# A change to a kernel

A Trainium2 kernel in Tile for eight cores. Each change is traced through the code before it is run; then its result is given, and at the end why.

## The inputs

From the reference program:

~~~python
D_MODEL = 2048
BATCH = 1
SEQ = 512
DEPTH = 1
CHUNK = 64
HEAD_DIM = 128
N_HEADS_SB = 8
N_HEADS_FOX = 8
W_SB = N_HEADS_SB * HEAD_DIM
W_FOX = N_HEADS_FOX * HEAD_DIM
MIX_WIDTH = W_SB + W_FOX
IN_COLS = 3 * W_SB + 3 * W_FOX + N_HEADS_FOX
D_FF = 4 * D_MODEL
Q_BLOCK = 128
EPS = 1e-6
kernel_name = "hybrid_stickbreaking_fox_block"
_drawn_inputs = setup_float32
def setup_float32(seed: int = 0) -> dict:
    key = jax.random.key(0)
    ks = jax.random.split(key, 12)
    f32 = jnp.float32
    x = jax.random.normal(ks[0], (BATCH, SEQ, D_MODEL), f32)
    g_attn = 1.0 + 0.05 * jax.random.normal(ks[1], (DEPTH, D_MODEL), f32)
    w_in = jax.random.normal(ks[2], (DEPTH, D_MODEL, IN_COLS), f32) * D_MODEL ** -0.5
    b_f = jax.random.uniform(ks[3], (DEPTH, N_HEADS_FOX), f32, 1.0, 4.0)
    g_out_sb = 1.0 + 0.05 * jax.random.normal(ks[4], (DEPTH, W_SB), f32)
    g_out_fox = 1.0 + 0.05 * jax.random.normal(ks[5], (DEPTH, W_FOX), f32)
    w_out = jax.random.normal(ks[6], (DEPTH, MIX_WIDTH, D_MODEL), f32) * MIX_WIDTH ** -0.5
    g_mlp = 1.0 + 0.05 * jax.random.normal(ks[7], (DEPTH, D_MODEL), f32)
    w_up = jax.random.normal(ks[8], (DEPTH, D_MODEL, D_FF), f32) * D_MODEL ** -0.5
    w_down = jax.random.normal(ks[9], (DEPTH, D_FF, D_MODEL), f32) * D_FF ** -0.5
    g_final = 1.0 + 0.05 * jax.random.normal(ks[10], (D_MODEL,), f32)
    return {"x": x, "g_attn": g_attn, "w_in": w_in, "b_f": b_f,
            "g_out_sb": g_out_sb, "g_out_fox": g_out_fox, "w_out": w_out,
            "g_mlp": g_mlp, "w_up": w_up, "w_down": w_down, "g_final": g_final}
def setup_float32(seed=0):
    import zlib
    import numpy as np
    out = dict(_drawn_inputs(seed))
    spreads = {}
    factors = {}
    for name, (base, spread) in spreads.items():
        noise = np.random.default_rng([zlib.crc32(name.encode()), seed]).standard_normal(out[name].shape)
        drawn = base * np.exp(spread * noise) if base else spread * noise
        out[name] = __import__('jax').numpy.asarray(drawn.astype(out[name].dtype))
    for name, factor in factors.items():
        out[name] = (out[name] * factor).astype(out[name].dtype)
    return out
def setup_inputs():
    return {k: jnp.asarray(v).astype(jnp.bfloat16) for k, v in setup_float32(0).items()}
~~~

## The kernel

This version passes the check below. Lines that stand in the diff are not repeated here, as marked.

~~~python
import numpy as np
from concourse import mybir, bass
BF = mybir.dt.bfloat16
F32 = mybir.dt.float32
ACT = mybir.ActivationFunctionType
OP = mybir.AluOpType
AX = mybir.AxisListType
EPS = 1e-6
SCALE = 128 ** -0.5
BIG = -1.0e30
def input_shard_spec():
    a = ("core_a", "core_b", "hbm")
    return {"w_up": (None, None, a), "w_down": (None, a, None)}
def kernel(tc, ins, outs):
    nc = tc.nc
    x, w_in, w_out = ins["x"], ins["w_in"], ins["w_out"]
    w_up, w_down = ins["w_up"], ins["w_down"]
# ... lines 18 to 27 stand in the diff
    with es:
        cp = es.enter_context(tc.sbuf_pool(name="cp", bufs=1))
        wp = es.enter_context(tc.sbuf_pool(name="wp", bufs=1))
        rp = es.enter_context(tc.sbuf_pool(name="rp", bufs=1))
        sp = es.enter_context(tc.sbuf_pool(name="sp", bufs=2))
        pp = es.enter_context(tc.psum_pool(name="pp", bufs=1))
        def ps(shape, dt=F32):
            return pp.tile(shape, dt, tag="mm", name="mm", bufs=3)
        def pz(shape, dt=F32):
            return pp.tile(shape, dt, tag="pz", name="pz", bufs=3)
        def pt_(shape, dt=F32):
            return pp.tile(shape, dt, tag="pt", name="pt", bufs=2)
        nc.scalar.preload_act_table_set("natural_log_exp_and_others")
        es.enter_context(tc.manual_schedule(engines={mybir.EngineType.PE,mybir.EngineType.DVE,mybir.EngineType.Activation}))
        early = tc.sbuf_pool(name="early", bufs=1)
        ep = early.__enter__()
        xt = []
        for i in range(4):
            xt.append(ep.tile([128, 2048], BF, name=f"x{i}"))
        def load_x(i):
            nc.sync.dma_start(out=xt[i][:], in_=x[0, i * 128:(i + 1) * 128, :])
        def load_w(dst, col, n=128):
            nc.sync.dma_start(
                out=dst,
                in_=w_in[0, :, bass.ds(sp_pid * n + col, n)].rearrange("(k p) c -> p k c", p=128))
        wq_s = ep.tile([128, 16, 128], BF, name="wq_s")
# ... lines 54 to 102 stand in the diff
        identf = cp.tile([128, 128], F32, name="identf")
        g.affine_select(out=identf[:], in_=onesf[:], pattern=[[-1, 128]], compare_op=OP.is_equal,
                        fill=0.0, base=0, channel_multiplier=1)
        epsb = cp.tile([128, 1], F32, name="epsb")
# ... lines 107 to 134 stand in the diff
        nc.vector.tensor_copy(gT[:], gp[:, 0:16])
        hT = [ep.tile([128, 16, 256], BF, name=f"hT{h}") for h in range(2)]
        def rstd_of(ss, n):
            lnv = sp.tile([128, 1], F32, tag="lnv", name="lnv", bufs=4)
            nc.scalar.activation(lnv[:], ss, ACT.Ln, bias=epsb[:], scale=1.0 / n)
            r = sp.tile([128, 1], F32, tag="rstd", name="rstd", bufs=4)
            nc.scalar.activation(r[:], lnv[:], ACT.Exp, scale=-0.5)
            return r
        rr = [None] * 4
        rb = cp.tile([128, 512], F32, name="rb")
        rbs = cp.tile([128, 512], F32, name="rbs")
        def norm_block(i):
            h, b = i // 2, i % 2
            for kq in range(2):
                tp = ps([128, 8, 128], BF)
                for k in range(8):
                    kk = kq * 8 + k
                    nc.tensor.transpose(tp[:, k, :], xt[i][:, kk * 128:(kk + 1) * 128], ident[:])
                nc.vector.tensor_tensor(
                    out=hT[h][:, kq * 8:(kq + 1) * 8, b * 128:(b + 1) * 128], in0=tp[:],
                    in1=gT[:, kq * 8:(kq + 1) * 8].unsqueeze(2).to_broadcast([128, 8, 128]), op=OP.mult)
            junk = sp.tile([128, 2048], BF, tag="part", name="part", bufs=2)
            ss = sp.tile([128, 1], F32, tag="ss", name="ss", bufs=4)
            nc.scalar.activation(junk[:], xt[i][:], ACT.Square, accum_out=ss[:])
            lnv = sp.tile([128, 1], F32, tag="lnv", name="lnv", bufs=4)
            nc.scalar.activation(lnv[:], ss[:], ACT.Ln, bias=epsb[:], scale=1.0 / 2048)
            r = cp.tile([128, 1], F32, name=f"rr{i}")
            nc.scalar.activation(r[:], lnv[:], ACT.Exp, scale=-0.5)
            rr[i] = r
        def norm_bcast(i):
            dg = sp.tile([128, 128], F32, tag="dg", name="dg")
            nc.vector.tensor_scalar(out=dg[:], in0=identf[:], scalar1=rr[i][:], scalar2=None, op0=OP.mult)
            p = pt_([128, 128])
# ... lines 168 to 178 stand in the diff
        kf = cp.tile([128, 512], BF, name="kf")
        vs = [cp.tile([128, 128], BF, name=f"vs{i}") for i in range(4)]
        vf = [cp.tile([128, 128], BF, name=f"vf{i}") for i in range(4)]
        fl = [cp.tile([128, 2], F32, name=f"fl{h}") for h in range(2)]
        def qkv_t(dst, w, h, sc, pre=None):
            p = ps([128, 256])
            for k in range(16):
                nc.tensor.matmul(p[:], lhsT=w[:, k, :], rhs=hT[h][:, k, :], start=(k == 0), stop=(k == 15))
            if pre is not None:
                for i in pre:
# ... lines 189 to 205 stand in the diff
            e = sp.tile([128, 2], F32, tag="g_e", name="g_e")
# ... lines 207 to 225 stand in the diff
            ss = sp.tile([128, 1], F32, tag="hss", name="hss", bufs=4)
            if rs is None:
                nc.scalar.activation(junk[:], o[:], ACT.Square, accum_out=ss[:])
            else:
                nc.scalar.activation(junk[:], o[:], ACT.Square, scale=rs[:], accum_out=ss[:])
            r = rstd_of(ss[:], 128.0)
            on = sp.tile([128, 128], BF, tag="on", name="on", bufs=4)
            if rs is None:
                nc.vector.tensor_scalar(out=on[:], in0=o[:], scalar1=r[:], scalar2=None, op0=OP.mult)
            else:
                nc.vector.tensor_scalar(out=on[:], in0=o[:], scalar1=r[:], scalar2=rs[:], op0=OP.mult, op1=OP.mult)
            yield
            tp = pt_([128, 128], BF)
            nc.tensor.transpose(tp[:], on[:], ident[:])
            nc.vector.tensor_scalar(out=mixT[i][:, head, :], in0=tp[:], scalar1=gT2[:, 16 + head:17 + head],
                                    scalar2=None, op0=OP.mult)
# ... lines 242 to 281 stand in the diff
                nc.scalar.activation(a[:], z[:], ACT.Exp)
                aT[jp] = a
            yield
            gens = []
            for b in range(2):
                i = 2 * h + b
                o = pt_([128, 128])
                for j in range(i + 1):
                    nc.tensor.matmul(o[:], lhsT=aT[j // 2][:, j % 2, b * 128:(b + 1) * 128], rhs=vs[j][:],
                                     start=(j == 0), stop=(j == i))
                gn = head_out(i, 0, o, None)
                next(gn)
                gens.append(gn)
            yield
            for gn in gens:
                fin_gen(gn)
        def fox(i):
# ... lines 299 to 308 stand in the diff
            p = sp.tile([128, 512], BF, tag="pf", name="pf")
            s = sp.tile([128, 1], F32, tag="psm", name="psm")
            nc.scalar.activation(p[:, 0:nk], z[:, 0:nk], ACT.Exp, bias=nm[:], accum_out=s[:])
            rs = sp.tile([128, 1], F32, tag="prs", name="prs")
            nc.vector.reciprocal(rs[:], s[:])
            yield
            tp = pt_([128, 4, 128], BF)
            for j in range(i + 1):
                nc.tensor.transpose(tp[:, j, :], p[:, j * 128:(j + 1) * 128], ident[:])
            pT = sp.tile([128, 4, 128], BF, tag="pT", name="pT")
            nc.vector.tensor_copy(pT[:, 0:i + 1, :], tp[:, 0:i + 1, :])
            yield
            o = pt_([128, 128])
            for j in range(i + 1):
                nc.tensor.matmul(o[:], lhsT=pT[:, j, :], rhs=vf[j][:], start=(j == 0), stop=(j == i))
            gn = head_out(i, 1, o, rs)
            next(gn)
            yield
            fin_gen(gn)
        def fin_gen(gn):
            for _ in gn:
# ... lines 330 to 337 stand in the diff
        def evac4(pt, banks):
            for c in range(4):
                if c % 2 == 0:
                    nc.scalar.activation(pt[:, c * 512:(c + 1) * 512], banks[c][:], ACT.Copy)
                else:
                    nc.vector.tensor_copy(pt[:, c * 512:(c + 1) * 512], banks[c][:])
        def outproj(cc, i):
            banks = []
            for c in range(4):
                p = ps([128, 512])
                for hd in range(2):
                    nc.tensor.matmul(p[:], lhsT=mixT[i][:, hd, :], rhs=wo[:, hd, c * 512:(c + 1) * 512],
                                     start=(hd == 0), stop=(hd == 1))
                banks.append(p)
# ... lines 352 to 394 stand in the diff
                for k in range(16):
                    nc.tensor.matmul(p[:], lhsT=wu[f // 2][:, k, (f % 2) * 128:(f % 2 + 1) * 128],
                                     rhs=hh[h][:, :, :, k, :], start=(k == 0), stop=(k == 15))
                r = sp.tile([128, 256], BF, tag="ur", name="ur", bufs=3)
                nc.scalar.activation(r[:], p[:], ACT.Relu)
                t = sp.tile([128, 256], BF, tag="u", name="u", bufs=12)
# ... lines 401 to 428 stand in the diff
                in_=fin[i][:])
# ... lines 430 to 512 stand in the diff
            u1 = []
            g1 = up(1, u1)
            e0, e1, e2, e3 = [final(cc, i, rcv2, fin) for i in range(4)]
# ... lines 516 to 527 stand in the diff
~~~

## The check

Each version is built for the chip and then run in the instruction-level simulator with its race detector on. The run must end, and the outputs must be finite and agree with the reference within bounds. A version can fail by a data race, a semaphore race, a deadlock, NaN or inf, wrong values, a read of memory that it has not written, or a refusal by the build. The simulator fills memory that was never written with NaN and refuses most reads of bytes that still belong to an earlier tile. Tile gives a tile its slot at its first write; tiles of one tag take their slots in the order in which the code first writes them, while other ready work may be reordered; a deadlock over slots is found when the kernel is built.

## Change 1, to the kernel above

~~~diff
--- before.py
+++ after.py
@@ -18,10 +18,9 @@
     out = outs[0]
     G8 = [list(range(8))]
     sp_pid = nc.sync.partition_id()
-    tab = np.zeros((128, 32), np.float32)
+    tab = np.zeros((128, 16), np.float32)
     for p in range(128):
         tab[p, p % 16] = 1.0
-        tab[p, 16 + p // 8] = 1.0
     tab_d = nc.inline_tensor(tab)
     from contextlib import ExitStack
     es = ExitStack()
@@ -54,49 +53,45 @@
         wk_s = ep.tile([128, 16, 128], BF, name="wk_s")
         wq_f = ep.tile([128, 16, 128], BF, name="wq_f")
         wk_f = ep.tile([128, 16, 128], BF, name="wk_f")
-        wv = ep.tile([128, 16, 257], BF, name="wv")
+        wvf = ep.tile([128, 16, 129], BF, name="wvf")
+        wvs = ep.tile([128, 16, 128], BF, name="wvs")
         load_x(0)
-        grow = cp.tile([34, 128], BF, name="grow")
+        grow = cp.tile([50, 128], BF, name="grow")
         nc.sync.dma_start(out=grow[0:16, :], in_=ins["g_attn"][0].rearrange("(k p) -> k p", p=128))
         load_x(1)
-        load_w(wq_s[:], 0)
+        load_w(wq_f[:], 3072)
         load_x(2)
         load_x(3)
-        load_w(wk_s[:], 1024)
+        load_w(wk_f[:], 4096)
         nc.sync.dma_start(out=grow[16:32, :], in_=ins["g_mlp"][0].rearrange("(k p) -> k p", p=128))
         nc.sync.dma_start(out=grow[32:33, :], in_=ins["g_out_sb"][0:1, bass.ds(sp_pid * 128, 128)])
         nc.sync.dma_start(out=grow[33:34, :], in_=ins["g_out_fox"][0:1, bass.ds(sp_pid * 128, 128)])
+        nc.sync.dma_start(out=grow[34:50, :], in_=ins["g_final"][:].rearrange("(k p) -> k p", p=128))
         bfr = cp.tile([128, 1], BF, name="bfr")
         nc.sync.dma_start(out=bfr[:], in_=ins["b_f"][0, bass.ds(sp_pid, 1)].partition_broadcast(128))
-        load_w(wq_f[:], 3072)
-        load_w(wk_f[:], 4096)
-        load_w(wv[:, :, 0:128], 2048)
-        load_w(wv[:, :, 128:256], 5120)
-        load_w(wv[:, :, 256:257], 6144, 1)
-        tabs = cp.tile([128, 32], F32, name="tabs")
+        load_w(wvf[:, :, 0:128], 5120)
+        load_w(wvf[:, :, 128:129], 6144, 1)
+        load_w(wq_s[:], 0)
+        load_w(wk_s[:], 1024)
+        load_w(wvs[:], 2048)
+        tabs = cp.tile([128, 16], F32, name="tabs")
         nc.sync.dma_start(out=tabs[:], in_=tab_d[:])
         wo = wp.tile([128, 2, 2048], BF, name="wo")
         nc.sync.dma_start(out=wo[:, 0, :], in_=w_out[0, bass.ds(sp_pid * 128, 128), :])
         nc.sync.dma_start(out=wo[:, 1, :], in_=w_out[0, bass.ds(sp_pid * 128 + 1024, 128), :])
-        xres = []
+        xr = cp.tile([64, 2048], BF, name="xr")
         for b in range(4):
-            t = cp.tile([128, 256], BF, name=f"xres{b}")
-            nc.sync.dma_start(out=t[:], in_=x[0, bass.ds(sp_pid * 16 + b * 128, 16), :]
-                              .rearrange("t (c d) -> (t c) d", c=8))
-            xres.append(t)
-        gfin = cp.tile([128, 256], BF, name="gfin")
-        nc.sync.dma_start(out=gfin[:], in_=ins["g_final"][:].rearrange("(c d) -> c d", c=8)
-                          .unsqueeze(0).to_broadcast([16, 8, 256]))
+            nc.sync.dma_start(out=xr[b * 16:(b + 1) * 16, :], in_=x[0, bass.ds(sp_pid * 16 + b * 128, 16), :])
         wu = []
         for c in range(4):
             t = wp.tile([128, 16, 256], BF, name=f"wu{c}")
             nc.sync.dma_start(out=t[:], in_=w_up[0, :, c * 256:(c + 1) * 256].rearrange("(k p) c -> p k c", p=128))
             wu.append(t)
         g = nc.gpsimd
-        ones = cp.tile([128, 512], BF, name="ones")
+        ones = cp.tile([128, 128], BF, name="ones")
         g.memset(ones[:], 1.0)
         ident = cp.tile([128, 128], BF, name="ident")
-        g.affine_select(out=ident[:], in_=ones[:, 0:128], pattern=[[-1, 128]], compare_op=OP.is_equal,
+        g.affine_select(out=ident[:], in_=ones[:], pattern=[[-1, 128]], compare_op=OP.is_equal,
                         fill=0.0, base=0, channel_multiplier=1)
         onesf = cp.tile([128, 128], F32, name="onesf")
         g.memset(onesf[:], 1.0)
@@ -107,28 +102,24 @@
         g.memset(epsb[:], EPS)
         zer = cp.tile([128, 512], BF, name="zer")
         g.memset(zer[:], 0.0)
-        nones = cp.tile([128, 512], BF, name="nones")
+        nones = cp.tile([128, 128], BF, name="nones")
         g.memset(nones[:], -1.0)
+        ntx = cp.tile([128, 128], BF, name="ntx")
+        g.affine_select(out=ntx[:], in_=nones[:], pattern=[[1, 128]], compare_op=OP.is_ge,
+                        fill=0.0, base=0, channel_multiplier=-1)
+        mq = cp.tile([128, 128], BF, name="mq")
+        g.affine_select(out=mq[:], in_=zer[:, 0:128], pattern=[[-1, 128]], compare_op=OP.is_ge,
+                        fill=BIG, base=0, channel_multiplier=1)
         negm = cp.tile([128, 2, 256], BF, name="negm")
         g.affine_select(out=negm[:], in_=zer[:].rearrange("p (a b) -> p a b", a=2), pattern=[[-128, 2], [1, 256]],
                         compare_op=OP.is_gt, fill=BIG, base=0, channel_multiplier=-1)
         ntri = cp.tile([128, 128], BF, name="ntri")
-        g.affine_select(out=ntri[:], in_=nones[:, 0:128], pattern=[[-1, 128]], compare_op=OP.is_ge,
+        g.affine_select(out=ntri[:], in_=nones[:], pattern=[[-1, 128]], compare_op=OP.is_ge,
                         fill=0.0, base=0, channel_multiplier=1)
-        ntx = cp.tile([128, 512], BF, name="ntx")
-        g.affine_select(out=ntx[:], in_=nones[:], pattern=[[1, 512]], compare_op=OP.is_ge,
-                        fill=0.0, base=0, channel_multiplier=-1)
-        mq = cp.tile([128, 128], BF, name="mq")
-        g.affine_select(out=mq[:], in_=zer[:, 0:128], pattern=[[-1, 128]], compare_op=OP.is_ge,
-                        fill=BIG, base=0, channel_multiplier=1)
-        sel = cp.tile([128, 8, 16, 8], BF, name="sel")
-        g.memset(sel[:], 0.0)
-        for c in range(8):
-            g.tensor_copy(sel[:, c, :, c], tabs[:, 0:16])
-        gsum = cp.tile([128, 16, 8], F32, name="gsum")
-        g.tensor_copy(gsum[:], tabs[:, 16:32].unsqueeze(2).to_broadcast([128, 16, 8]))
         bf32 = cp.tile([128, 1], F32, name="bf32")
         g.tensor_copy(bf32[:], bfr[:])
+        esel = cp.tile([128, 16], BF, name="esel")
+        g.tensor_copy(esel[:], tabs[:])
         gT = cp.tile([128, 16], F32, name="gT")
         gp = pt_([128, 64], BF)
         nc.tensor.transpose(gp[:, 0:16], grow[0:16, :], ident[0:16, 0:16])
@@ -168,11 +159,11 @@
             nc.tensor.matmul(p[:], lhsT=onesf[:], rhs=dg[:], start=True, stop=True)
             nc.vector.tensor_copy(rb[:, i * 128:(i + 1) * 128], p[:])
             nc.vector.tensor_scalar(out=rbs[:, i * 128:(i + 1) * 128], in0=p[:], scalar1=SCALE, scalar2=None, op0=OP.mult)
-        gT2 = cp.tile([128, 18], F32, name="gT2")
+        gT2 = cp.tile([128, 34], F32, name="gT2")
         def gains2():
             gp2 = pt_([128, 64], BF)
-            nc.tensor.transpose(gp2[:, 0:34], grow[:, :], ident[0:34, 0:34])
-            nc.vector.tensor_copy(gT2[:], gp2[:, 16:34])
+            nc.tensor.transpose(gp2[:, 0:50], grow[:, :], ident[0:50, 0:50])
+            nc.vector.tensor_copy(gT2[:], gp2[:, 16:50])
         qs = cp.tile([128, 512], BF, name="qs")
         ks = cp.tile([128, 512], BF, name="ks")
         qf = cp.tile([128, 512], BF, name="qf")
@@ -189,17 +180,21 @@
                     norm_bcast(i)
             nc.vector.tensor_tensor(out=dst[:, h * 256:(h + 1) * 256], in0=p[:],
                                     in1=(rbs if sc else rb)[:, h * 256:(h + 1) * 256], op=OP.mult)
-        def qkv_v(i):
+        def qkv_v(i, fox_side):
             h, b = i // 2, i % 2
-            p = ps([128, 257])
+            n = 129 if fox_side else 128
+            w = wvf if fox_side else wvs
+            p = ps([128, n])
             for k in range(16):
-                nc.tensor.matmul(p[:], lhsT=hT[h][:, k, b * 128:(b + 1) * 128], rhs=wv[:, k, :],
+                nc.tensor.matmul(p[:], lhsT=hT[h][:, k, b * 128:(b + 1) * 128], rhs=w[:, k, :],
                                  start=(k == 0), stop=(k == 15))
-            nc.vector.tensor_scalar(out=fl[h][:, b:b + 1], in0=p[:, 256:257], scalar1=rr[i][:], scalar2=bf32[:],
-                                    op0=OP.mult, op1=OP.add)
-            nc.vector.tensor_scalar(out=vs[i][:], in0=p[:, 0:128], scalar1=rr[i][:], scalar2=None, op0=OP.mult)
-            nc.scalar.activation(vf[i][:], p[:, 128:256], ACT.Copy, scale=rr[i][:])
-        lfb = {}
+            if fox_side:
+                nc.vector.tensor_scalar(out=fl[h][:, b:b + 1], in0=p[:, 128:129], scalar1=rr[i][:], scalar2=bf32[:],
+                                        op0=OP.mult, op1=OP.add)
+            nc.scalar.activation((vf if fox_side else vs)[i][:], p[:, 0:128], ACT.Copy, scale=rr[i][:])
+        lfs = []
+        dgh = cp.tile([128, 4, 128], BF, name="dgh")
+        dgl = cp.tile([128, 4, 128], BF, name="dgl")
         def gates(h):
             ab = sp.tile([128, 2], F32, tag="g_ab", name="g_ab")
             nc.scalar.activation(ab[:], fl[h][:], ACT.Abs)
@@ -207,19 +202,33 @@
             nc.scalar.activation(e[:], ab[:], ACT.Exp, scale=-1.0)
             l = sp.tile([128, 2], F32, tag="g_l", name="g_l")
             nc.scalar.activation(l[:], e[:], ACT.Ln, bias=1.0)
+            yield
             lf = sp.tile([128, 2], F32, tag="g_lf", name="g_lf")
             nc.vector.scalar_tensor_tensor(out=lf[:], in0=fl[h][:], scalar=0.0, in1=l[:], op0=OP.min, op1=OP.subtract)
-            hib = sp.tile([128, 2], BF, tag="g_hi", name="g_hi")
+            hib = cp.tile([128, 2], BF, name=f"lfh{h}")
             nc.vector.tensor_copy(hib[:], lf[:])
-            lo = sp.tile([128, 2], F32, tag="g_lo", name="g_lo")
-            nc.vector.tensor_tensor(out=lo[:], in0=lf[:], in1=hib[:], op=OP.subtract)
+            lob = cp.tile([128, 2], BF, name=f"lfl{h}")
+            nc.vector.tensor_tensor(out=lob[:], in0=lf[:], in1=hib[:], op=OP.subtract)
+            lfs.append((hib, lob))
+            yield
+            cps = pt_([128, 2])
             for b in range(2):
                 i = 2 * h + b
-                th = cp.tile([128, 128], BF, name=f"lfh{i}")
-                tl = cp.tile([128, 128], BF, name=f"lfl{i}")
-                nc.vector.tensor_scalar(out=th[:], in0=ones[:, 0:128], scalar1=lf[:, b:b + 1], scalar2=None, op0=OP.mult)
-                nc.vector.tensor_scalar(out=tl[:], in0=ones[:, 0:128], scalar1=lo[:, b:b + 1], scalar2=None, op0=OP.mult)
-                lfb[i] = (th, tl)
+                for j in range(i + 1):
+                    for t in range(2):
+                        nc.tensor.matmul(cps[:, b:b + 1], lhsT=(ntx if j == i else nones)[:],
+                                         rhs=lfs[j // 2][t][:, j % 2:j % 2 + 1], start=(b == 0 and j == 0 and t == 0),
+                                         stop=True, skip_group_check=True)
+            cs = sp.tile([128, 2], F32, tag="g_c", name="g_c")
+            nc.vector.tensor_copy(cs[:], cps[:])
+            chi = sp.tile([128, 2], BF, tag="g_chi", name="g_chi")
+            nc.vector.tensor_copy(chi[:], cs[:])
+            clo = sp.tile([128, 2], F32, tag="g_clo", name="g_clo")
+            nc.vector.tensor_tensor(out=clo[:], in0=cs[:], in1=chi[:], op=OP.subtract)
+            for b in range(2):
+                i = 2 * h + b
+                nc.vector.tensor_scalar(out=dgh[:, i, :], in0=ident[:], scalar1=cs[:, b:b + 1], scalar2=None, op0=OP.mult)
+                nc.vector.tensor_scalar(out=dgl[:, i, :], in0=ident[:], scalar1=clo[:, b:b + 1], scalar2=None, op0=OP.mult)
         mixT = [cp.tile([128, 2, 128], BF, name=f"mixT{i}") for i in range(4)]
         def head_out(i, head, o, rs):
             junk = sp.tile([128, 128], BF, tag="hj", name="hj")
@@ -242,40 +251,40 @@
         def sb(h):
             n2 = h + 1
             q = qs[:, h * 256:(h + 1) * 256]
-            zp, hi, lo = [], [], []
-            for jp in range(n2):
+            zp, hi, lo, abt = {}, {}, {}, {}
+            for jp in reversed(range(n2)):
                 z = pz([128, 2, 256])
-                nc.tensor.matmul(z[:], lhsT=ident[:],
-                                 rhs=(negm[:] if jp == h else zer[:].rearrange("p (a b) -> p a b", a=2)),
-                                 start=True, stop=True)
                 for jj in range(2):
                     j = 2 * jp + jj
-                    nc.tensor.matmul(z[:, jj, :], lhsT=ks[:, j * 128:(j + 1) * 128], rhs=q, start=False, stop=True,
+                    nc.tensor.matmul(z[:, jj, :], lhsT=ks[:, j * 128:(j + 1) * 128], rhs=q, start=(jj == 0), stop=True,
                                      skip_group_check=True)
-                zp.append(z)
+                if jp == h:
+                    nc.tensor.matmul(z[:], lhsT=ident[:], rhs=negm[:], start=False, stop=True, skip_group_check=True)
+                zp[jp] = z
             for jp in reversed(range(n2)):
-                z = zp[jp]
                 ab = sp.tile([128, 2, 256], F32, tag="ab", name="ab")
-                nc.scalar.activation(ab[:], z[:], ACT.Abs)
+                nc.scalar.activation(ab[:], zp[jp][:], ACT.Abs)
                 nc.scalar.activation(ab[:], ab[:], ACT.Exp, scale=-1.0)
                 nc.scalar.activation(ab[:], ab[:], ACT.Ln, bias=1.0)
+                abt[jp] = ab
+                yield
                 s = sp.tile([128, 2, 256], F32, tag="spl", name="spl")
-                nc.vector.scalar_tensor_tensor(out=s[:], in0=z[:], scalar=0.0, in1=ab[:], op0=OP.max, op1=OP.add)
+                nc.vector.scalar_tensor_tensor(out=s[:], in0=zp[jp][:], scalar=0.0, in1=ab[:], op0=OP.max, op1=OP.add)
                 th = sp.tile([128, 2, 256], BF, tag="sphi", name="sphi", bufs=3)
                 nc.vector.tensor_copy(th[:], s[:])
                 tl = sp.tile([128, 2, 256], BF, tag="splo", name="splo", bufs=3)
                 nc.vector.tensor_tensor(out=tl[:], in0=s[:], in1=th[:], op=OP.subtract)
-                hi.insert(0, th)
-                lo.insert(0, tl)
-            yield
-            aT = [None] * n2
+                hi[jp] = th
+                lo[jp] = tl
+            yield
+            aT = {}
             for jp in reversed(range(n2)):
                 z = zp[jp]
                 for jj in range(2):
                     j = 2 * jp + jj
                     seq = [(jq, t) for jq in range(j, 2 * n2) for t in (hi, lo)]
                     for n, (jq, t) in enumerate(seq):
-                        nc.tensor.matmul(z[:, jj, :], lhsT=(ntri[:] if jq == j else nones[:, 0:128]),
+                        nc.tensor.matmul(z[:, jj, :], lhsT=(ntri[:] if jq == j else nones[:]),
                                          rhs=t[jq // 2][:, jq % 2, :], start=False, stop=True,
                                          skip_group_check=True)
                 a = sp.tile([128, 2, 256], BF, tag="aT", name="aT", bufs=3)
@@ -299,10 +308,9 @@
             nk = (i + 1) * 128
             z = pz([128, 512])
             nc.tensor.matmul(z[:, 0:nk], lhsT=qf[:, i * 128:(i + 1) * 128], rhs=kf[:, 0:nk], start=True, stop=True)
-            for j in range(i + 1):
-                for t in range(2):
-                    nc.tensor.matmul(z[:, j * 128:nk], lhsT=lfb[j][t][:], rhs=ntx[:, 0:nk - j * 128],
-                                     start=False, stop=True, skip_group_check=True)
+            for d in (dgh, dgl):
+                nc.tensor.matmul(z[:, 0:nk], lhsT=ones[:], rhs=d[:, 0:i + 1, :], start=False, stop=True,
+                                 skip_group_check=True)
             nc.tensor.matmul(z[:, i * 128:nk], lhsT=ident[:], rhs=mq[:], start=False, stop=True, skip_group_check=True)
             nm = sp.tile([128, 1], F32, tag="nm", name="nm")
             nc.vector.tensor_reduce(out=nm[:], in_=z[:, 0:nk], axis=AX.X, op=OP.max, negate=True)
@@ -330,8 +338,8 @@
                 pass
         rcv = [rp.tile([128, 2048], BF, name=f"rcv{b}") for b in range(4)]
         hh = [rp.tile([128, 2, 8, 16, 16], BF, name=f"hh{h}") for h in range(2)]
-        x1 = [cp.tile([128, 256], F32, name=f"x1_{b}") for b in range(4)]
-        r2 = [cp.tile([128, 1], F32, name=f"r2_{b}") for b in range(4)]
+        wT = [cp.tile([128, 16, 16], F32, name=f"wT{b}") for b in range(4)]
+        ev2 = [cp.tile([128, 16], F32, name=f"ev2_{b}") for b in range(4)]
         def a2a(cc, sem, dst, src):
             inc = cc.remote_dma_broadcast_einops(dst[:], src[:], remote_sem=sem, rearrange="R (S t) f -> S (R t) f")
             cc.wait_inc(sem, inc, acquire=[dst[:]])
@@ -352,43 +360,42 @@
             pt = sp.tile([128, 2048], BF, tag="part", name="part", bufs=2)
             evac4(pt, banks)
             a2a(cc, cc.sems[i], rcv[i], pt)
-        def sum8(rc):
-            y = pz([128, 256])
-            for c in range(8):
-                nc.tensor.matmul(y[:], lhsT=sel[:, c, :, :], rhs=rc[:, c * 256:(c + 1) * 256], start=(c == 0), stop=(c == 7))
+        def sum8(rc, i=None):
+            y = pz([128, 16, 16])
+            if i is not None:
+                for k in range(16):
+                    nc.tensor.matmul(y[:, k, :], lhsT=xr[:, k * 128:(k + 1) * 128], rhs=ident[0:64, i * 16:(i + 1) * 16],
+                                     start=(k == 0), stop=True, skip_group_check=True)
+            for k in range(16):
+                nc.tensor.matmul(y[:, k, :], lhsT=rc[:, k * 128:(k + 1) * 128], rhs=esel[:],
+                                 start=(k == 0 and i is None), stop=True, skip_group_check=True)
             return y
-        def gsq(src):
-            junk = sp.tile([128, 256], BF, tag="j2", name="j2")
-            ss = sp.tile([128, 1], F32, tag="ss2", name="ss2")
-            nc.scalar.activation(junk[:], src, ACT.Square, accum_out=ss[:])
-            gs = pt_([128, 1])
-            nc.tensor.matmul(gs[:], lhsT=gsum[:].rearrange("p a b -> p (a b)"), rhs=ss[:], start=True, stop=True)
+        def colsum(sq):
+            gs = pt_([128, 16])
+            for k in range(16):
+                nc.tensor.matmul(gs[:], lhsT=ones[:], rhs=sq[:, k, :], start=(k == 0), stop=(k == 15))
             return gs
+        def bk(t):
+            return t[:].unsqueeze(1).to_broadcast([128, 16, 16])
+        def bt(t):
+            return t.unsqueeze(2).to_broadcast([128, 16, 16])
         def mid(cc, i):
             h, b = i // 2, i % 2
-            y = sum8(rcv[i])
-            nc.vector.tensor_tensor(out=x1[i][:], in0=y[:], in1=xres[i][:], op=OP.add)
-            xb = sp.tile([128, 256], BF, tag="xb", name="xb")
-            nc.vector.tensor_copy(xb[:], x1[i][:])
-            yield
-            tp = pt_([128, 2, 128], BF)
-            for hf in range(2):
-                nc.tensor.transpose(tp[:, hf, :], xb[:, hf * 128:(hf + 1) * 128], ident[:])
+            y = sum8(rcv[i], i)
             xs = sp.tile([128, 16, 16], BF, tag="xs", name="xs")
-            nc.vector.tensor_tensor(
-                out=xs[:].rearrange("p (c a) t -> p a t c", a=2),
-                in0=tp[:].rearrange("p a (t c) -> p a t c", c=8),
-                in1=gT2[:, 0:16].rearrange("p (c a) -> p a c", a=2).unsqueeze(2).to_broadcast([128, 2, 16, 8]),
-                op=OP.mult)
+            nc.vector.tensor_tensor(out=xs[:], in0=y[:], in1=bt(gT2[:, 0:16]), op=OP.mult)
             inc = cc.remote_dma_broadcast_einops(hh[h][:, b].rearrange("p r k t -> p r (k t)"),
                                                  xs[:].rearrange("p k t -> p (k t)"),
                                                  remote_sem=cc.sems[4 + i], repeat="R p f -> S p R f")
             cc.wait_inc(cc.sems[4 + i], inc, acquire=[hh[h][:, b].rearrange("p r k t -> p r (k t)")])
-            yield
-            gs = gsq(x1[i][:])
-            v = sp.tile([128, 1], F32, tag="v2", name="v2")
+            sq = sp.tile([128, 16, 16], BF, tag="sq", name="sq")
+            nc.scalar.activation(sq[:], y[:], ACT.Square)
+            yield
+            gs = colsum(sq)
+            v = sp.tile([128, 16], F32, tag="v2", name="v2")
             nc.vector.tensor_scalar(out=v[:], in0=gs[:], scalar1=1.0 / 2048, scalar2=EPS, op0=OP.mult, op1=OP.add)
-            nc.vector.reciprocal(r2[i][:], v[:])
+            nc.vector.tensor_tensor(out=wT[i][:], in0=y[:], in1=bk(v), op=OP.mult)
+            nc.vector.scalar_tensor_tensor(out=ev2[i][:], in0=v[:], scalar=EPS, in1=v[:], op0=OP.mult, op1=OP.mult)
         def up(h, u):
             for f in range(8):
                 p = ps([128, 256])
@@ -401,28 +408,50 @@
                 nc.vector.tensor_tensor(out=t[:], in0=r[:], in1=r[:], op=OP.mult)
                 u.append(t)
                 yield
-        def down(cc, i, u, rcv2):
+        def down(cc, i, u, rcv2, hook=None):
             b = i % 2
             banks = []
             for c in range(4):
                 p = ps([128, 512])
                 for f in range(8):
-                    nc.tensor.matmul(p[:], lhsT=u[f][:, b * 128:(b + 1) * 128], rhs=wd[f // 2][:, f % 2, c * 512:(c + 1) * 512],
+                    nc.tensor.matmul(p[:], lhsT=u[f][:, b * 128:(b + 1) * 128], rhs=wd[c][:, f, :],
                                      start=(f == 0), stop=(f == 7))
-                banks.append(p)
-            pt = sp.tile([128, 2048], BF, tag="part", name="part", bufs=2)
-            evac4(pt, banks)
+                if c == 0:
+                    pt = sp.tile([128, 2048], BF, tag="part", name="part", bufs=2)
+                if c % 2 == 0:
+                    nc.scalar.activation(pt[:, c * 512:(c + 1) * 512], p[:], ACT.Copy)
+                else:
+                    nc.vector.tensor_copy(pt[:, c * 512:(c + 1) * 512], p[:])
+                if hook is not None and c in hook:
+                    hook[c]()
             a2a(cc, cc.sems[i], rcv2[i], pt)
         def final(cc, i, rcv2, fin):
             y = sum8(rcv2[i])
-            xo = sp.tile([128, 256], F32, tag="xo", name="xo")
-            nc.vector.scalar_tensor_tensor(out=xo[:], in0=y[:], scalar=r2[i][:], in1=x1[i][:], op0=OP.mult, op1=OP.add)
-            yield
-            gs = gsq(xo[:])
-            r = rstd_of(gs[:], 2048.0)
-            fo = sp.tile([128, 256], BF, tag="fo", name="fo")
-            nc.vector.scalar_tensor_tensor(out=fo[:], in0=xo[:], scalar=r[:], in1=gfin[:], op0=OP.mult, op1=OP.mult)
-            inc = cc.remote_dma_broadcast_einops(fin[i][:], fo[:], remote_sem=cc.sems[4 + i], repeat="R p f -> S p R f")
+            s = sp.tile([128, 16, 16], F32, tag="xo", name="xo")
+            nc.vector.tensor_tensor(out=s[:], in0=y[:], in1=wT[i][:], op=OP.add)
+            sq = sp.tile([128, 16, 16], BF, tag="sq", name="sq")
+            nc.scalar.activation(sq[:], s[:], ACT.Square)
+            sg = sp.tile([128, 16, 16], F32, tag="sg", name="sg")
+            nc.vector.tensor_tensor(out=sg[:], in0=s[:], in1=bt(gT2[:, 18:34]), op=OP.mult)
+            yield
+            gs = colsum(sq)
+            m = sp.tile([128, 16], F32, tag="v2", name="v2")
+            nc.vector.scalar_tensor_tensor(out=m[:], in0=gs[:], scalar=1.0 / 2048, in1=ev2[i][:], op0=OP.mult, op1=OP.add)
+            nc.scalar.activation(m[:], m[:], ACT.Ln)
+            r = sp.tile([128, 16], F32, tag="r3", name="r3")
+            nc.scalar.activation(r[:], m[:], ACT.Exp, scale=-0.5)
+            ft = sp.tile([128, 2, 16, 8], BF, tag="ft", name="ft")
+            nc.vector.tensor_tensor(out=ft[:].rearrange("p a t c -> p c a t"),
+                                    in0=sg[:].rearrange("p (c a) t -> p c a t", a=2),
+                                    in1=r[:].unsqueeze(1).unsqueeze(1).to_broadcast([128, 8, 2, 16]), op=OP.mult)
+            yield
+            tp = pt_([128, 2, 128], BF)
+            for a in range(2):
+                nc.tensor.transpose(tp[:, a, :], ft[:, a, :, :].rearrange("p t c -> p (t c)"), ident[:])
+            fo = sp.tile([128, 2, 128], BF, tag="fo", name="fo")
+            nc.vector.tensor_copy(fo[:], tp[:])
+            inc = cc.remote_dma_broadcast_einops(fin[i][:], fo[:].rearrange("p a d -> p (a d)"),
+                                                 remote_sem=cc.sems[4 + i], repeat="R p f -> S p R f")
             cc.wait_inc(cc.sems[4 + i], inc, acquire=[fin[i][:]])
             nc.sync.dma_start(
                 out=out[0, i * 128:(i + 1) * 128, :].rearrange("(r t) (c d) -> (t c) r d", r=8, c=8),
@@ -430,83 +459,91 @@
         with tc.collective(replica_groups=G8, shared_outs=[t[:] for t in rcv] + [t[:] for t in hh], sems=8) as cc:
             norm_block(0)
             norm_block(1)
-            qkv_t(qs, wq_s, 0, 1, (0, 1))
+            qkv_t(qf, wq_f, 0, 1, (0, 1))
             norm_block(2)
             norm_block(3)
-            qkv_t(qs, wq_s, 1, 1, (2, 3))
             gains2()
+            qkv_t(kf, wk_f, 0, 0)
+            qkv_t(qf, wq_f, 1, 1, (2, 3))
+            qkv_v(0, 1)
+            qkv_v(1, 1)
+            ga = gates(0)
+            next(ga)
+            qkv_t(kf, wk_f, 1, 0)
+            next(ga)
+            qkv_v(2, 1)
+            qkv_v(3, 1)
+            gb = gates(1)
+            next(gb)
+            fin_gen(ga)
+            qkv_t(qs, wq_s, 0, 1)
+            next(gb)
+            f0, f1, f2, f3 = [fox(i) for i in range(4)]
+            next(f0)
+            next(f1)
             qkv_t(ks, wk_s, 0, 0)
+            fin_gen(gb)
             s0 = sb(0)
+            next(s0)
+            next(f0)
+            next(f1)
+            next(s0)
+            next(f2)
+            qkv_t(qs, wq_s, 1, 1)
+            next(f0)
+            next(f1)
+            next(s0)
+            fin_gen(f0)
+            fin_gen(f1)
             qkv_t(ks, wk_s, 1, 0)
-            next(s0)
             s1 = sb(1)
-            qkv_t(qf, wq_f, 0, 1)
+            next(s1)
+            next(f2)
+            qkv_v(0, 0)
+            qkv_v(1, 0)
             next(s1)
             next(s0)
-            qkv_t(qf, wq_f, 1, 1)
-            qkv_t(kf, wk_f, 0, 0)
+            next(f2)
             next(s1)
-            qkv_t(kf, wk_f, 1, 0)
-            qkv_v(0)
-            qkv_v(1)
-            gates(0)
-            next(s0)
-            f0, f1, f2, f3 = [fox(i) for i in range(4)]
-            qkv_v(2)
-            next(f0)
-            next(f1)
+            qkv_v(2, 0)
             fin_gen(s0)
-            qkv_v(3)
-            gates(1)
-            next(f0)
-            next(f1)
+            next(f3)
+            qkv_v(3, 0)
+            fin_gen(f2)
             next(s1)
-            next(f0)
-            next(f1)
-            next(f2)
             next(f3)
-            fin_gen(f0)
-            fin_gen(f1)
+            outproj(cc, 0)
+            next(f3)
+            next(s1)
+            outproj(cc, 1)
+            fin_gen(f3)
             fin_gen(s1)
-            outproj(cc, 0)
-            next(f2)
-            next(f3)
-            outproj(cc, 1)
-            next(f2)
-            next(f3)
             m0, m1, m2, m3 = [mid(cc, i) for i in range(4)]
             next(m0)
-            fin_gen(f2)
-            fin_gen(f3)
             outproj(cc, 2)
-            next(m0)
-            next(m1)
-            outproj(cc, 3)
             next(m1)
             fin_gen(m0)
+            outproj(cc, 3)
             fin_gen(m1)
+            early.__exit__(None, None, None)
+            lp = es.enter_context(tc.sbuf_pool(name="lp", bufs=1))
+            wd = [lp.tile([128, 8, 512], BF, name=f"wd{c}") for c in range(4)]
+            fin = [lp.tile([128, 8, 256], BF, name=f"fin{b}") for b in range(4)]
             u0 = []
             g0 = up(0, u0)
             next(g0)
             next(m2)
             next(g0)
-            next(m2)
+            fin_gen(m2)
             next(m3)
             next(g0)
-            next(m3)
-            fin_gen(m2)
-            next(g0)
             fin_gen(m3)
+            for c in range(4):
+                nc.vector.tensor_copy(wd[c][0:1, 0, 0:1], ident[0:1, 0:1])
+            for c in range(4):
+                nc.sync.dma_start(out=wd[c][:], in_=w_down[0, :, c * 512:(c + 1) * 512].rearrange("(k p) c -> p k c", p=128))
             fin_gen(g0)
-        early.__exit__(None, None, None)
-        lp = es.enter_context(tc.sbuf_pool(name="lp", bufs=1))
-        wd = []
-        for c in range(4):
-            t = lp.tile([128, 2, 2048], BF, name=f"wd{c}")
-            nc.sync.dma_start(out=t[:], in_=w_down[0, c * 256:(c + 1) * 256, :].rearrange("(k p) c -> p k c", p=128))
-            wd.append(t)
         rcv2 = rcv
-        fin = [lp.tile([128, 8, 256], BF, name=f"fin{b}") for b in range(4)]
         with tc.collective(replica_groups=G8, shared_outs=[t[:] for t in rcv2] + [t[:] for t in fin], sems=8) as cc:
             down(cc, 0, u0, rcv2)
             down(cc, 1, u0, rcv2)
@@ -516,12 +553,14 @@
             next(g1)
             next(e0)
             next(g1)
+            next(e0)
+            next(e1)
+            next(g1)
             fin_gen(e0)
             next(e1)
             next(g1)
             fin_gen(e1)
             fin_gen(g1)
             down(cc, 2, u1, rcv2)
-            down(cc, 3, u1, rcv2)
-            fin_gen(e2)
+            down(cc, 3, u1, rcv2, {1: lambda: next(e2), 2: lambda: next(e2), 3: lambda: fin_gen(e2)})
             fin_gen(e3)
~~~

### Trace

1. Hunks in order.
- `tab` shrinks to 16 columns.
- Loads: `wv` splits into `wvf` [128,16,129] and `wvs` [128,16,128]. `grow` grows to 50 rows, taking g_final in rows 34-49. `xr` [64,2048] replaces `xres` and `gfin`.
- Constants: `ones`, `nones` and `ntx` become [128,128], `sel` and `gsum` go, and `esel` [128,16] comes.
- `gT2` gets 34 columns.
- `qkv_v` splits by side; `gates` becomes a generator that writes `dgh`/`dgl`.
- `sb`: start flags move and there is one more yield per `jp`. `fox`: two matmuls replace the `lfb` loop.
- `sum8`, `colsum`, `mid` and `final` work on transposed data. `down` evacuates bank by bank with hooks, and `wd` is split by column.
- The driver order is rewritten. `early` closes inside the first collective, and `wd` gets a one-element DVE write before its DMA.

2. Tables and gains. `gp2[:, 0:50]` is the transpose of `grow`, and `gp2[:, 16:50]` lands in `gT2`. Row 32 gives column 16, which `head_out` reads as `16 + head`. Row 34 gives column 18, which `final` reads as `gT2[:, 18:34]`. All 50 rows are loaded. `esel[p, p % 16] = 1` comes from `tabs`. Closed.

3. `qkv_v`. The fox side writes 129 fp32 columns (516 B of a 2 KiB bank). Column 128 is the gate column, since `load_w(wvf[:, :, 128:129], 6144, 1)` fills it. `rr[i]` comes from `norm_block(i)`, which precedes every call. `rb` and `rbs` for half 0 come through `pre=(0, 1)` of the first `qf` call, and for half 1 through `(2, 3)`, before `kf` half 1 and `qs`. Closed.

4. `gates`: is accumulation in `cps` safe with only one start? For h=0, the matmul at b=0, j=0, t=0 clears the bank's bits and writes column 0. The lo term adds to it. Column 1 has its bit clear, so its first write overwrites and later ones add. The Trainium skill's PSUM page states this overwrite-or-add rule. For h=1, i=3, j runs 0..3 and `lfs[0]`, `lfs[1]` both exist. `ntx` is -1 where col >= p, so `cs[m]` = minus the sum of lf over p <= m, plus the full sums of earlier blocks. `ones.T @ diag(cs)` puts cs[col] on every query row, which equals the old term. Closed on values.

5. `sb`. With `start=(jj == 0)`, jj=0 clears the bank and jj=1 finds clear bits, so it overwrites. `negm` then adds to written columns. Yields: s0 has 4 and s1 has 5. The driver calls s0 four times then `fin_gen`, and s1 five times then `fin_gen`. `sphi` has bufs=3: one for s0 and two for s1. Closed.

6. `sum8`, `mid` and `final`. `xr` rows i*16..i*16+15 against `ident[0:64, i*16:(i+1)*16]` give x transposed into `y[:, k, :]`. `rc` against `esel` adds the eight ranks. With k=0 starting, the other k overwrite once and then add. In `final`, s = v·x1 + Y, and `ev2` = EPS·v·v, so rsqrt(mean(s²) + EPS·v²) scales s as needed. Every DVE op has at most one PSUM input (`y`, `gs` or `tp`). Closed.

7. `down`, `wd` and `lp`. `wd[c][:, f, :]` holds rows f*128+p and columns c*512 on, matching `u[f]`. The DVE dummy write precedes the DMA of the same tile, a tracked write-after-write. The last reads of `early` tiles are in `qkv_v(3, 0)`, earlier in the code. Hooks 1, 2, 3 walk the two yields of `e2` and its end. How the collective enters is left out; nothing printed faults it.

8. `pz` slots (3): f0, f1, s0, then f2 takes a slot freed by the exp of f0 or f1. s1 takes two and f3 the third, since f1, f2 and s0 are finished with theirs (f2's first stage and s0's third stage come earlier). `pt` tiles are not carried across a yield. Closed.

9. SBUF tags of `fox` under the new order. `sp` has bufs=2, and `pf`, `psm`, `prs` and `pT` name no bufs, so each has two slots. The driver runs:
- `next(f0)`, `next(f1)` (first stages)
- `next(s0)`, `next(f0)`, `next(f1)` (second stages)
- `next(s0)`, `next(f2)` (first stage of f2)
- `qkv_t(qs, wq_s, 1, 1)`
- `next(f0)`, `next(f1)` (third stages).

`pf`: `p` of f0 and f1 is last read by the transposes of the second stage, before f2. Fine. `psm`: `s` is last read by `reciprocal` in the first stage. Fine. `pT`: two are live until the third stages, and f2's `pT` is written only in its second stage, after them. Fine.

10. `prs`: who still needs the first two? `rs = sp.tile([128, 1], F32, tag="prs", name="prs")` is first written by `nc.vector.reciprocal(rs[:], s[:])` in the first stage. f0's `rs` takes one slot and f1's the other. Their readers stand in the third stage, reached through `gn = head_out(i, 1, o, rs)` and `next(gn)`: the ACT `Square` with `scale=rs[:]`, and the DVE `tensor_scalar` with `scalar2=rs[:]`. f2's first stage writes a third `prs`, and at that point neither third stage has run.

11. Can the third writer be passed over? The `manual_schedule` line names PE, DVE and Activation, so the DVE keeps the code's order. f2's `reciprocal` needs a `prs` slot. The slot is released only after f0's `tensor_scalar` into `on`, which stands later on the same DVE. That `tensor_scalar` cannot run before the `reciprocal`, so the cycle closes within one engine. Taking f1's slot instead gives the same cycle.

12. Did the old order avoid it? Before the change, f0 and f1 made three calls each before `next(f2)`, so both `rs` had been read. That order used exactly two slots; moving f2 ahead of the third stages needs three. The diff does not touch the `rs` line, and the `sp` pool line still says `bufs=2`.

13. Of the other tags, `v2`, `sq`, `sg` and `xo` have two users at most between allocation and last read (e0 and e1 overlap; e2 comes after both). `on` and `ss` with bufs=4 suffice. No second fault is found.

14. Weighing: the arithmetic, PSUM flags and shapes hold. The `prs` cycle is independent of timing and of data, and it is met while slots are assigned at build. The forecast is a deadlock on f2's `reciprocal` waiting for a slot whose last reader is a later DVE instruction. The remaining doubt is only whether the manual schedule holds DVE to code order.

Verdict before the run: it deadlocks (chance of passing: 4 in 100).

### Result

The version deadlocked.

~~~text
concourse.bass_interp.DeadlockException: Deadlock detected!
Tile prs_683 (needed by I-684, InstReciprocal from kernel.py::321) is waiting for a slot of tag 'prs' (without tag= or offset=, a tile's tag is its name) of pool 'sp' (bufs=2); all of that tag's slots are held by prs_593, prs_605.
If the tiles on a line above must be live at the same time, raise bufs= for their tag or give some of them another tag.
Core 0, ins I-702, InstTensorTensor from kernel.py::181 deadlocked waiting for instruction I-684, InstReciprocal from kernel.py::321 to start in instruction I-702
Core 0, ins I-713, InstTensorScalarPtr from kernel.py::245 deadlocked waiting for instruction I-702, InstTensorTensor from kernel.py::181 to start in instruction I-713
Core 0, ins I-725, InstTensorScalarPtr from kernel.py::245 deadlocked waiting for instruction I-713, InstTensorScalarPtr from kernel.py::245 to start in instruction I-725
Core 0, ins I-735, InstMatmult from kernel.py::248 deadlocked waiting for instruction I-713, InstTensorScalarPtr from kernel.py::245 to complete in instruction I-735
Core 0, ins I-736, InstTensorScalarPtr from kernel.py::249 deadlocked waiting for instruction I-735, InstMatmult from kernel.py::248 to complete in instruction I-736
Core 0, ins I-736, InstTensorScalarPtr from kernel.py::249 deadlocked waiting for instruction I-725, InstTensorScalarPtr from kernel.py::245 to start in instruction I-736
Core 0, ins I-738, InstMatmult from kernel.py::248 deadlocked waiting for instruction I-725, InstTensorScalarPtr from kernel.py::245 to complete in instruction I-738
Core 0, ins I-738, InstMatmult from kernel.py::248 deadlocked waiting for instruction I-735, InstMatmult from kernel.py::248 to start in instruction I-738
Core 0, ins I-739, InstTensorScalarPtr from kernel.py::249 deadlocked waiting for instruction I-738, InstMatmult from kernel.py::248 to complete in instruction I-739
Core 0, ins I-739, InstTensorScalarPtr from kernel.py::249
~~~

## Trying a fix

Step 10 of the trace found this fault and step 11 its cycle: prs_593 and prs_605 are the `rs` tiles of f0 and f1, and prs_683 is that of f2, whose I-684 waits. The repair gives tag 'prs' a third slot, because three values overlap in the new order.

~~~diff
--- before.py
+++ after.py
@@ -318,5 +318,5 @@
             s = sp.tile([128, 1], F32, tag="psm", name="psm")
             nc.scalar.activation(p[:, 0:nk], z[:, 0:nk], ACT.Exp, bias=nm[:], accum_out=s[:])
-            rs = sp.tile([128, 1], F32, tag="prs", name="prs")
+            rs = sp.tile([128, 1], F32, tag="prs", name="prs", bufs=3)
             nc.vector.reciprocal(rs[:], s[:])
             yield
~~~

With three slots f2's `reciprocal` starts at once, and the third stages of f0 and f1 release two slots before f3's `rs` is written, so no fourth is needed. The extra slot costs a few bytes per partition. `psm`, `pf` and `pT` are read before their third writer. What remains is a second fault behind the first: the pool `lp` entered inside the collective, or the values of the transposed path, neither of which has run. Chance of passing: 84 in 100.

The patched version passed the check.

The pass confirms that a third `prs` slot removes the deadlock, and that the pool `lp` and the transposed path hold in this check; the patched version was not run on a chip. The patch cures the fault for the check and gives up no part of the change, only one small slot. By the code, moving the first `next(f2)` behind the third stages of f0 and f1 would also do, at the price of the new interleaving. That was not run.

## Why change 1 failed

The deciding rule comes from the message and the code: a slot of a tag is released only after the last use of its tile, here a read, and an engine that keeps code order cannot reach a reader that stands behind the waiting writer. Before the change, the three calls each of f0 and f1 ahead of the first `next(f2)` kept two slots enough for the same `rs` line.

On a chip. The build stops while the instructions are being ordered, so no program exists and nothing reaches a chip.

The trace in hindsight. The forecast was right, by the right cause. Two wordings are wrong if read literally. Step 1 has `xr` replace `gfin`, but g_final moves to rows 34-49 of `grow`. Step 4 adds the sums of earlier blocks with a plus, but `nones` is -1, so they are subtracted too.

Steps 9 to 12 decided it, and they hold.

The doubt left in step 14, whether the manual schedule holds DVE to code order, is settled: the message has I-702 wait for I-684 to start, and I-713 for I-702.

Step 13's finding of no second fault agrees with the pass of the patched version, and so does step 9 on `pf`, `psm` and `pT`: all of those tags keep their slot counts. Step 7 left the collective's entry open, and the passing run shows no fault there in the check.

To carry over. When a change reorders interleaved generators under a fixed engine order, count for each tag how many tiles are live from first write to last use across the yields. Compare that count with `bufs`, small [128, 1] tiles such as `rs` included. A count above `bufs` makes the later writer wait; it is a deadlock where a use that must release the slot itself waits for that writer, through engine order or through data.
